# A change to a kernel

A Trainium2 kernel in raw Bass. Each change is traced through the code before it is run; then its result is given, and at the end why.

## The inputs

From the reference program:

~~~python
D_MODEL = 1024
BATCH = 1
SEQ = 256
DEPTH = 2
CTX_LEN = 256
GRID_W = 64
W_A = D_MODEL // 4
A_GROUPS = 4
A_CHUNK = 128
W_B = D_MODEL // 4
CONV_W = 3
HEAD_DIM = 64
W_C = D_MODEL // 2
N_HEADS = W_C // HEAD_DIM
N_KV = 2
WINDOW = 128
BLOCK = 128
MIX_WIDTH = W_A + W_B + W_C
ROPE_BASE = 10000.0
QUARTER = HEAD_DIM // 4
ATTN_SCALE = HEAD_DIM ** -0.5
EPS = 1e-6
SPLITS = (W_A, 2 * W_A, 2 * W_A + W_B, 2 * W_A + 2 * W_B, 2 * W_A + 3 * W_B,
          2 * W_A + 3 * W_B + W_C, 2 * W_A + 3 * W_B + W_C + N_KV * HEAD_DIM)
KV_START = 2 * W_A + 3 * W_B + W_C
IN_COLS = KV_START + 2 * N_KV * HEAD_DIM
N_EXPERTS = 16
N_GROUPS = 4
EXPERTS_PER_GROUP = N_EXPERTS // N_GROUPS
TOP_K = 2
D_EXPERT = 512
kernel_name = "hybrid_parallel_mixer_diffusion_trunk"
_drawn_inputs = setup_inputs
def setup_inputs(seed: int = 0) -> dict:
    key = jax.random.key(seed)
    ks = jax.random.split(key, 24)
    f32 = jnp.float32
    def nrm(k, shape, s):
        return jax.random.normal(k, shape, f32) * s
    return {
        "x": nrm(ks[0], (BATCH, SEQ, D_MODEL), 1.0),
        "c": nrm(ks[1], (BATCH, D_MODEL), 1.0),
        "ctx": nrm(ks[2], (BATCH, CTX_LEN, D_MODEL), 1.0),
        "c_ctx": nrm(ks[3], (D_MODEL,), 1.0),
        "w_mod": nrm(ks[4], (DEPTH, D_MODEL, 6 * D_MODEL), 0.5 * D_MODEL ** -0.5),
        "b_mod": nrm(ks[5], (DEPTH, 6 * D_MODEL), 0.02),
        "norm1_g": 1.0 + nrm(ks[6], (DEPTH, D_MODEL), 0.02),
        "norm2_g": 1.0 + nrm(ks[7], (DEPTH, D_MODEL), 0.02),
        "w_in": nrm(ks[8], (DEPTH, D_MODEL, IN_COLS), D_MODEL ** -0.5),
        "gmlp_g": 1.0 + nrm(ks[9], (DEPTH, W_A), 0.02),
        "w_s": nrm(ks[10], (DEPTH, A_GROUPS, A_CHUNK, A_CHUNK), A_CHUNK ** -0.5),
        "b_s": nrm(ks[11], (DEPTH, A_GROUPS, A_CHUNK), 0.02),
        "conv_w": nrm(ks[12], (DEPTH, CONV_W, W_B), CONV_W ** -0.5),
        "attn_sink": nrm(ks[13], (DEPTH, N_HEADS), 0.5),
        "w_out": nrm(ks[14], (DEPTH, MIX_WIDTH, D_MODEL), MIX_WIDTH ** -0.5),
        "router_w": nrm(ks[15], (D_MODEL, N_EXPERTS), D_MODEL ** -0.5),
        "router_b": nrm(ks[16], (N_EXPERTS,), 0.01),
        "w_gate": nrm(ks[17], (DEPTH, N_EXPERTS, D_MODEL, D_EXPERT), D_MODEL ** -0.5),
        "w_up": nrm(ks[18], (DEPTH, N_EXPERTS, D_MODEL, D_EXPERT), D_MODEL ** -0.5),
        "w_down": nrm(ks[19], (DEPTH, N_EXPERTS, D_EXPERT, D_MODEL), D_EXPERT ** -0.5),
        "final_g": 1.0 + nrm(ks[20], (D_MODEL,), 0.02),
    }
def setup_inputs(seed=0):
    import zlib
    import numpy as np
    out = dict(_drawn_inputs(seed))
    spreads = {}
    factors = {'gmlp_g': 6.049, 'b_s': 8.0, 'attn_sink': 21.756, 'final_g': 8.779}
    for name, (base, spread) in spreads.items():
        noise = np.random.default_rng([zlib.crc32(name.encode()), seed]).standard_normal(out[name].shape)
        drawn = base * np.exp(spread * noise) if base else spread * noise
        out[name] = __import__('jax').numpy.asarray(drawn.astype(out[name].dtype))
    for name, factor in factors.items():
        out[name] = (out[name] * factor).astype(out[name].dtype)
    return out
~~~

## The kernel

This version passes the check below. Parts that the changes do not touch are left out, as marked.

~~~python
from contextlib import ExitStack
import numpy as np
import concourse.bass as bass
from concourse import mybir
F32 = mybir.dt.float32
I32 = mybir.dt.int32
U32 = mybir.dt.uint32
ALU = mybir.AluOpType
ACT = mybir.ActivationFunctionType
AX = mybir.AxisListType.X
P = 128
MB = 1 << 20
# ... lines 13 to 15 left out
SLOTS = 64
# ... lines 17 to 19 left out
N_CONST = 664
R_BEFORE, R_ONES, R_PREFIX = 0, 128, 256
# ... lines 22 to 30 left out
    consts = np.concatenate([
        np.eye(P), cos2[0], cos2[1], sin2[0], sin2[1],
        np.where(j > i, MASKED, 0.0), np.where(i > j, MASKED, 0.0),
        (i % 32 == np.arange(16)), np.tile(np.arange(8), (P, 1)),
    ], axis=1).astype(np.float32)
# ... lines 36 to 38 left out
    before = (np.arange(n_experts)[None, :] < np.arange(n_experts + 1)[:, None]).reshape(1, -1)
# ... lines 40 to 42 left out
        self.sem, self.total = sem, total
    def at(self, layer, n):
        return layer * self.total + n
# ... lines 46 to 49 left out
        while self.flying and sum(n for n, _, _ in self.flying) + nbytes > self.limit:
# ... lines 51 to 56 left out
        self.eng, self.sem, self.n = eng, sem, 0
# ... lines 58 to 61 left out
    def link(self, ins):
        self.eng.wait_ge(self.sem, self.inc(ins))
def hybrid_trunk(nc, x, c, ctx, c_ctx, w_mod, b_mod, norm1_g, norm2_g, w_in, gmlp_g, w_s, b_s,
                 conv_w, attn_sink, w_out, router_w, router_b, w_gate, w_up, w_down, final_g,
                 consts, rconsts, out):
    DEPTH, D, _ = w_mod.shape
    KD = D // P
    W_A = gmlp_g.shape[1]
    A_GROUPS = w_s.shape[1]
    NH = attn_sink.shape[1]
    HD = 64
    NKV = 2
    W_C = NH * HD
    W_B = conv_w.shape[2]
# ... lines 76 to 78 left out
    IN_COLS = w_in.shape[2]
    KV2 = IN_COLS - COL_K
    SCALE = HD ** -0.5
    NE = w_gate.shape[1]
    FE = w_gate.shape[3]
    KF = FE // P
    NX, NALL = 2, 4
    MODW = 6 * D
    NTILE = 2 * NALL * P // SLOTS + NE
    NP = 6 * DEPTH
    HK = KD // 2
    MQ = D // 4
    FIRST = 4
    NT = [NALL if l < DEPTH - 1 else NX for l in range(DEPTH)]
    es = ExitStack()
    with es:
        def sb(name, shape, dt=F32):
            return es.enter_context(nc.sbuf_tensor(name, shape, dt))
        def sem(name):
            return es.enter_context(nc.semaphore(name))
        def lsem(name):
            return [sem(f"{name}_{l}") for l in range(DEPTH)]
        mod_d = nc.dram_tensor("mod_rows", [DEPTH, 2, MODW], F32).ap()
        hsort = nc.dram_tensor("h_by_expert", [NTILE * SLOTS, D], F32).ap()
        ysort = nc.dram_tensor("y_by_expert", [NTILE * SLOTS, D], F32).ap()
        SLOT = 2 * KD * FE + KF * D
        big = sb("weight_ring", [P, RING * SLOT])
        xres = sb("residual", [P, NALL, D])
        ybuf = sb("conv_y", [P, D])
        vbuf = sb("gmlp_v", [P, D])
        qkbuf = sb("qk_tokens", [P, NALL * (W_C + 256) + NALL * P])
        qtbuf = sb("q_k_transposed", [P, 4096])
        cst = sb("consts_sb", [P, N_CONST])
        mrow = sb("modulation_sums", [P, MQ])
        esum = sb("sink_minus_max", [P, NH])
        wst = sb("w_s_transposed", [P, A_GROUPS, P])
# ... lines 115 to 122 stand in the diff
        st = sb("row_stats", [P, 6, NALL + 1])
        mx = sb("score_max", [P, NH])
        nmx = sb("minus_max", [P, 2, NH])
        rsum = sb("prob_sum", [P, 2, NH])
        esink = sb("sink_prob", [P, NH])
        rden = sb("inverse_sum", [P, NH])
        posf = sb("slot_numbers_f", [P, 2, NALL])
        posi = sb("slot_numbers", [P, 2, NALL], I32)
# ... lines 131 to 148 left out
        def ht(l):
            return work(l, 0, 4096).rearrange("p (k t) -> p k t", k=KD)
# ... lines 151 to 156 left out
        sct = work(0, 9984, 256).rearrange("p (k m) -> p k m", k=KD)
# ... lines 158 to 160 left out
            return work(l, 10240 + 512 * i, 512)
        def probt(l, i):
            return work(l, 11264 + 512 * i, 512).rearrange("p (k q) -> p k q", k=4)
        def wmodbuf(m):
            a = KD * IN_COLS + (m % 2) * HK * D if m not in (2, 3) else 2 * SLOT + (m % 2) * HK * D
            return big[:, a:a + HK * D].rearrange("p (k n) -> p k n", k=HK)
        def ybuf2(t, k):
            a = 4096 + 1024 * (2 * (t % 3) + k)
            return big[:, a:a + 1024]
        rt0 = 8192
        def chosen_experts(l):
            return work(l, rt0 + 896, (NALL + 1) * NE)
# ... lines 173 to 175 left out
        qk = qkbuf[:, 0:NALL * QW].rearrange("p (t n) -> p t n", t=NALL)
# ... lines 177 to 179 left out
        rows = qtbuf[:, 0:P]
        ws_raw = qtbuf[:, P:P + 512].rearrange("p (h q) -> p h q", h=A_GROUPS)
        qT = qtbuf[:, 0:2048].rearrange("p (b t) -> p b t", b=4)
        kz = qtbuf[:, 2048:4096].rearrange("p (z v t) -> p z v t", z=2, v=NKV)
        h2 = qtbuf[:, :].rearrange("p (t n) -> p t n", t=NALL)
        hrow = qkbuf[0:SLOTS, 0:1024]
        hTe = qkbuf[:, 1024:1536].rearrange("p (k s) -> p k s", k=KD)
# ... lines 187 to 189 left out
        ysb = qkbuf[:, 2816:3328]
# ... lines 191 to 196 stand in the diff
        s_ctp = sem('s_c_transposed')
# ... lines 198 to 203 stand in the diff
        s_mtp = Stage(sem("s_mtp"), 1)
        s_mt = Stage(sem("s_mt"), 1)
        s_wsp = Stage(sem("s_wsp"), 1)
        s_wst = Stage(sem("s_wst"), 1)
        s_ss = Stage(sem("s_ss"), 4)
        s_hr = Stage(sem("s_hr"), 4)
# ... lines 210 to 215 stand in the diff
        s_pj = Stage(sem("s_proj"), 20)
# ... lines 217 to 227 left out
        s_nsink = Stage(sem("s_nsink"), 1)
# ... lines 229 to 289 left out
        def proj_jobs(l):
            jobs = [("q", t, "A") for t in range(NT[l])]
            jobs += [("kv", t, "V") for t in range(NALL)]
# ... lines 293 to 296 left out
        win_at = {"q": 0, "kv": W_C, "v": W_C + KV2, "c": W_C + KV2 + W_A, "z": W_C + KV2 + W_A + W_B,
                  "b": W_C + KV2 + W_A + 2 * W_B, "u": W_C + KV2 + W_A + 3 * W_B}
        MOD_JOBS = {0: 4, 1: 5, 2: 6, 3: 7, 5: 8, 7: 9, 9: 10, 11: 11, 12: 12, 13: 13, 14: 14, 15: 15,
# ... lines 300 to 306 stand in the diff
                   "z": (COL_Z, W_B), "b": (COL_B, W_B), "u": (COL_U, W_A)}
        def steps(l):
            return [(t, h) for t in range(NT[l]) for h in range(NH)]
        def keys(t):
            return (0, 512) if t < NX else (256, 256)
        def pt_engine(i):
# ... lines 313 to 321 stand in the diff
        @block.sync
        def _(sp):
            def load_mod(m):
                l, n, kh = m // 12, m // 2 % 6, m % 2
                if m >= FIRST:
                    sp.wait_ge(s_modpe, m - 1 if m > FIRST + 1 else FIRST)
                window.room(2 * MB)
                window.started(2 * MB, s_wm[m % 4], 16 * (m // 4 + 1))
                sp.dma_start(wmodbuf(m), w_mod[l, kh * HK * P:(kh + 1) * HK * P, n * D:(n + 1) * D]
                             .rearrange("(k p) n -> p k n", p=P)).then_inc(s_wm[m % 4], 16)
            def load_win(l, g):
                c0, n = cols_of[g]
                window.room(n * 4 * D)
                window.started(n * 4 * D, s_win[g].sem, s_win[g].at(l, 16))
                sp.dma_start(win(l, g), w_in[l, :, c0:c0 + n].rearrange("(k p) n -> p k n", p=P)).then_inc(s_win[g].sem, 16)
# ... lines 337 to 340 left out
            def load_small(l):
                sp.dma_start(ws_raw, w_s[l].rearrange("h p q -> p h q")).then_inc(s_small.sem, 16)
                for h in range(A_GROUPS):
                    r = 64 * (h % 2)
# ... lines 345 to 354 stand in the diff
                    for hf in range(2):
# ... lines 356 to 359 left out
            def load_expert(l, e, n):
                r = n % RING
                for i, (dst, src) in enumerate(expert_parts(l, e, n)):
# ... lines 363 to 365 left out
            def load_expert_looped(l, e, n, use):
                r, q = n % RING, (n - 1) % RING
                before = use if n > l else use - 1
                for i, (dst, src) in enumerate(expert_parts(l, e, n)):
                    if i < 3:
                        sp.wait_ge(s_we[q][i + 3], before * 16 + weights_at(l, q, 0))
# ... lines 372 to 393 stand in the diff
                for _ in range(3):
                    load_mod(m)
                    m += 1
            load_mod(m)
            for l in range(DEPTH):
                sp.wait_ge(s_pj.sem, s_pj.at(l, 2 * NT[l] + NALL + 4))
                load_expert(l, 0, l)
                if l == 0:
                    for m in range(20, 24):
                        load_mod(m)
                    sp.wait_ge(s_modpe, 24)
# ... lines 405 to 410 stand in the diff
                for s in range(NT[l] // 2):
# ... lines 412 to 414 left out
                sp.dma_start(vbuf[:, :], norm2_g[l].partition_broadcast(P)).then_inc(s_a2.sem, 16)
                sp.wait_ge(s_qtp.sem, s_qtp.at(l, NALL))
                sp.dma_start(work(l, 9216, 528), rconsts).then_inc(s_rc.sem, 16)
# ... lines 418 to 423 stand in the diff
                sp.wait_ge(s_scat.sem, s_scat.at(l, 32 * NT[l]))
                load_expert(l, 2, l + 2)
                if l + 1 < DEPTH:
                    load_small(l + 1)
# ... lines 428 to 447 left out
                else:
                    sp.wait_ge(s_scat.sem, s_scat.at(l, 32 * NT[l]))
                    sp.dma_start(qtbuf[:, 0:D], final_g.partition_broadcast(P)).then_inc(s_fg, 16)
            for t in range(NX):
                sp.wait_ge(s_fin, t + 1)
                sp.dma_start(out[0, t * P:(t + 1) * P, :], hr(DEPTH - 1, t)).then_inc(s_out, 16)
            sp.wait_ge(s_out, 16 * NX)
        @block.gpsimd
        def _(pool):
# ... lines 457 to 462 stand in the diff
                                       mrow[s:P:32, :], accum_op=ALU.add).then_inc(s_modw, 16)
            pl = Tally(pool, s_pl)
            def inv_root(dst, src, n):
                pl.link(nc.gpsimd.tensor_scalar(dst, src, 1.0 / n, EPS, ALU.mult, ALU.add))
# ... lines 467 to 474 stand in the diff
                for t in range(NALL):
# ... lines 476 to 481 stand in the diff
                    inv_root(st[:, 5, t:t + 1], st[:, 4, t:t + 1], W_A).then_inc(s_rv.sem, 1)
                if l == 0:
                    store_mod(range(4, 10))
# ... lines 485 to 488 left out
                    store_mod(range(10, 12))
                for t in range(NT[l]):
                    pool.wait_ge(s_ss2.sem, s_ss2.at(l, t + 1))
                    inv_root(st[:, 3, t:t + 1], st[:, 2, t:t + 1], D).then_inc(s_r2.sem, 1)
# ... lines 493 to 528 left out
            for t in range(NX):
                pool.wait_ge(s_ssf, t + 1)
                inv_root(st[:, 1, t:t + 1], st[:, 0, t:t + 1], D).then_inc(s_rf, 1)
        @block.scalar
        def _(act):
# ... lines 534 to 550 stand in the diff
                        if t == 1:
                            scale_low(l - 1, 2)
                        act.wait_ge(s_comb.sem, s_comb.at(l - 1, t + 1))
                    elif t in (0, NX):
                        act.wait_ge(s_x[t // NX], 16)
                    if t >= 2:
                        act.wait_ge(s_ta.sem, s_ta.at(l, 2 * (t - 1)))
                    nc.scalar.activation(hr(l, t % 2), xres[:, t, :], ACT.Square, accum_out=st[:, 0, t:t + 1]).then_inc(s_ss.sem, 1)
# ... lines 559 to 571 stand in the diff
                    bank = pb[n % 4]
                    N = NT[l] * P
                    if kind == "q":
                        ins = nc.scalar.copy(qk[:, i, 0:W_C], bank[:, :])
                    elif kind == "v":
                        ins = nc.scalar.activation(vt[:, i, :], bank[:, 0:W_A], ACT.Gelu_apprx_tanh)
                    elif kind == "c":
                        ins = nc.scalar.copy(cz(l)[:, i, 0:N], bank[:, 0:N])
                    elif kind == "b":
                        ins = nc.scalar.copy(mixt(l)[:, 2 + i, 0:N], bank[:, 0:N])
# ... lines 582 to 587 stand in the diff
                    act.wait_ge(s_qtp.sem, s_qtp.at(l, t + 1))
                    nc.scalar.copy(qT[:, :, t * P:(t + 1) * P], pb[4 + 2 * (t % 2)][:, :].rearrange("p (b t) -> p b t", b=4)).then_inc(s_qtA.sem, 1)
                S = steps(l)
                def copy_pt(i):
                    if i >= 0 and pt_engine(i) == "A":
# ... lines 593 to 596 left out
                        nc.scalar.copy(probt(l, i % 2)[:, 0:n // P, :], pb[6 + i % 2][:, 0:n].rearrange("p (k q) -> p k q", q=P)).then_inc(s_ptA.sem, 1)
# ... lines 598 to 600 left out
                for i, (t, h) in enumerate(S):
# ... lines 602 to 611 left out
                    nc.scalar.activation(prob(l, i % 2)[:, 0:n], pb[4 + i % 2][:, 0:n], ACT.Exp, bias=nmx[:, t % 2, h:h + 1],
                                         scale=SCALE, accum_out=rsum[:, t % 2, h:h + 1]).then_inc(s_ex.sem, 1)
# ... lines 614 to 624 left out
                for t in range(NT[l]):
# ... lines 626 to 632 left out
                    nc.scalar.copy(hr(l, t % 2)[:, 0:512], pb[4 + 2 * (t % 2)][:, :]).then_inc(s_h2A.sem, 1)
# ... lines 634 to 640 left out
                with act.Fori(0, total) as T:
# ... lines 642 to 646 left out
                    nc.scalar.copy(ysb, pb[4][:, :]).then_inc(s_y[l], 1)
# ... lines 648 to 653 left out
            l = DEPTH - 1
            for t in range(NX):
                act.wait_ge(s_comb.sem, s_comb.at(l, t + 1))
# ... lines 657 to 689 stand in the diff
                            copied = s_tA if hf == 0 else s_tV
                            pe.wait_ge(copied.sem, copied.at(l, t - 1))
                        for k in range(4):
# ... lines 693 to 704 stand in the diff
                            pe.wait_ge(s_pA.sem, s_pA.at(l, evacuated(J, n - 3, "A")))
                        else:
                            pe.wait_ge(s_pV.sem, s_pV.at(l, evacuated(J, n - 3, "V")))
                    N = cols_of[kind][1]
                    for k in range(KD):
                        if kind in ("q", "kv", "v"):
                            mm = pe.matmul(bank[:, 0:N], ht(l)[:, k, i * P:(i + 1) * P], win(l, kind)[:, k, :],
                                           start=(k == 0), stop=(k == KD - 1))
                        else:
# ... lines 714 to 719 stand in the diff
                    pe.wait_ge(s_mr, 10)
                for t in range(NALL):
                    if t < NX:
                        pe.wait_ge(s_rope.sem, s_rope.at(l, t + 1))
                    else:
                        pe.wait_ge(s_pV.sem, s_pV.at(l, NALL))
# ... lines 726 to 732 left out
                    for b in range(2):
                        mm = pe.transpose(pb[5 + 2 * (t % 2)][:, b * P:(b + 1) * P], qk[:, t, W_C + b * P:W_C + (b + 1) * P], ident)
                    mm.then_inc(s_qtp.sem, 1)
                pe.wait_ge(s_vn.sem, s_vn.at(l, NT[l]))
                pe.wait_ge(s_pA.sem, s_pA.at(l, evacuated(J, len(J), "A")))
                pe.wait_ge(s_pV.sem, s_pV.at(l, evacuated(J, len(J), "V")))
                for j in range(2):
                    for t in range(NT[l]):
                        for r in range(2):
                            h = 2 * j + r
                            mm = pe.matmul(pb[j][64 * r:64 * r + 64, t * P:(t + 1) * P], vt[:, t, h * 64:(h + 1) * 64], wst[:, h, :],
# ... lines 744 to 797 left out
                if l == 0:
                    pe.wait_ge(s_mr, NP)
# ... lines 800 to 805 left out
                def out_job(n):
# ... lines 807 to 809 left out
                    for k in range(KD):
                        mm = pe.matmul(pb[2 + n % 2][:, :], mixt(l)[:, k, t * P:(t + 1) * P], wout(l)[:, k, hf * 512:(hf + 1) * 512],
                                       start=(k == 0), stop=(k == KD - 1))
                    mm.then_inc(s_op.sem, 1)
                def turn_h2(t):
                    pe.wait_ge(s_h2.sem, s_h2.at(l, t + 1))
                    for hf in range(2):
# ... lines 817 to 819 left out
                        for k in range(4):
                            kk = 4 * hf + k
# ... lines 822 to 827 stand in the diff
                        pe.wait_ge(s_lqc.sem, s_lqc.at(l, t))
                    for k in range(KD):
                        j = k % 4
                        mm = pe.matmul(pb[0][32 * j:32 * j + NE, 0:P], rwb[:, k, :], hr(l, t % 2)[:, k * P:(k + 1) * P],
                                       start=(k < 4), stop=(k >= 4), tile_position=(0, 32 * j))
                    mm.then_inc(s_lq.sem, 1)
# ... lines 834 to 852 left out
                W = (NT[l] + 1) * NE
                pe.matmul(pb[1][:, 0:W], rc[:, R_BEFORE:R_BEFORE + P], chosen_experts(l)[:, 0:W], start=True, stop=False)
                for u in range(1, NT[l] + 1):
                    mm = pe.matmul(pb[1][:, u * NE:W], rc[:, R_ONES:R_ONES + P], chosen_experts(l)[:, 0:W - u * NE],
                                   start=False, stop=(u == NT[l]))
                mm.then_inc(s_pre.sem, 1)
                def turn_rows():
                    for k in range(KD):
                        mm = pe.transpose(pb[5][:, k * SLOTS:(k + 1) * SLOTS], hrow[:, k * P:(k + 1) * P], ident[0:SLOTS, 0:SLOTS])
                    mm.then_inc(s_hTp[l], 1)
                def tile(T, n):
# ... lines 864 to 895 left out
                    mm = down(1)
# ... lines 897 to 914 left out
        def _(dve):
# ... lines 916 to 918 left out
            def rows1(l, t):
                dve.wait_ge(s_r1.sem, s_r1.at(l, t + 1))
                V.tensor_scalar(hr(l, t % 2), xres[:, t, :], st[:, 1, t:t + 1], None, ALU.mult).then_inc(s_hr.sem, 1)
# ... lines 922 to 939 stand in the diff
                        if t + 1 >= 2:
# ... lines 941 to 953 stand in the diff
                        r3 = ropet(l).rearrange("p (h a b c) -> p h a b c", a=2, b=2, c=16)
                        sn = cst[:, C_SIN + t * HD:C_SIN + (t + 1) * HD].rearrange("p (a b c) -> p a b c", a=2, b=2)
                        cs = cst[:, C_COS + t * HD:C_COS + (t + 1) * HD]
                        nh = QW // HD
                        for a in range(2):
                            for b in range(2):
                                ins = V.tensor_tensor(r3[:, :, a, b, :], q3[:, :, a, 1 - b, :],
                                                      sn[:, a, b, :].unsqueeze(1).broadcast_to([P, nh, 16]), ALU.mult)
# ... lines 962 to 964 left out
                        V.tensor_tensor(qk[:, t, :], qk[:, t, :], ropet(l), ALU.add).then_inc(s_rope.sem, 1)
                        dve.wait_ge(s_rope.sem, s_rope.at(l, t + 1))
                def norm_v(t):
                    link(V.tensor_tensor(yc_flat[:, 0:W_A], vt[:, t, :], vt[:, t, :], ALU.mult))
                    V.tensor_reduce(st[:, 4, t:t + 1], yc_flat[:, 0:W_A], AX, ALU.add).then_inc(s_vs.sem, 1)
                    dve.wait_ge(s_rv.sem, s_rv.at(l, t + 1))
                    V.scalar_tensor_tensor(out=vt[:, t, :], in0=vt[:, t, :], scalar=st[:, 5, t:t + 1], in1=gvb[:, :],
                                           op0=ALU.mult, op1=ALU.mult).then_inc(s_vn.sem, 1)
# ... lines 973 to 1075 left out
                for t in range(NT[l]):
                    s = t // NX
                    g1 = cz(l).rearrange("p j t -> p (j t)") if s == 0 else ybuf[:, :]
                    for hf in range(2):
# ... lines 1080 to 1083 left out
                        V.tensor_tensor(tmp, pb[2 + n % 2][:, :], g1[:, half], ALU.mult).then_inc(s_og.sem, 1)
                        dve.wait_ge(s_og.sem, s_og.at(l, n + 1))
                        V.tensor_tensor(xres[:, t, half], xres[:, t, half], tmp, ALU.add).then_inc(s_ox.sem, 1)
# ... lines 1087 to 1092 left out
                W = NT[l] * NE
# ... lines 1094 to 1096 left out
                cmp_ = ra(8, 256)
                gsum, gone = ra(7)[:, 0:16], ra(7)[:, 16:32]
# ... lines 1099 to 1104 stand in the diff
                t3 = lambda ap: ap[:, 0:W].rearrange("p (t e) -> p t e", e=NE)
                def rank(dst, src, nb):
                    c4 = cmp_[:, 0:nb * 16].rearrange("p (b i j) -> p b i j", i=4, j=4)
                    v = src[:, 0:nb * 4].rearrange("p (b j) -> p b j", j=4)
                    for i in range(4):
                        if i > 0:
                            ins = V.tensor_tensor(c4[:, :, i, 0:i], v[:, :, i:i + 1].broadcast_to([P, nb, i]), v[:, :, 0:i], ALU.is_gt)
                        if i < 3:
                            ins = V.tensor_tensor(c4[:, :, i, i + 1:4], v[:, :, i:i + 1].broadcast_to([P, nb, 3 - i]), v[:, :, i + 1:4], ALU.is_ge)
# ... lines 1114 to 1122 left out
                V.scalar_tensor_tensor(out=chosen[:, 0:W].rearrange("p (b j) -> p b j", j=4), in0=kept[:, 0:W].rearrange("p (b j) -> p b j", j=4),
                                       scalar=2.0, in1=gone[:, 0:B].unsqueeze(2).broadcast_to([P, B, 4]),
                                       op0=ALU.is_lt, op1=ALU.mult).then_inc(s_msk.sem, 1)
# ... lines 1126 to 1164 left out
                with dve.Fori(0, total) as T:
                    for hf in range(2):
                        dve.wait_ge(s_si[l], T * 2 + (hf + 1))
                        V.tensor_tensor(ae[:, hf * 256:(hf + 1) * 256], sg[:, hf * 256:(hf + 1) * 256], pb[hf][SLOTS:P, 0:256],
                                        ALU.mult).then_inc(s_a[l], 1)
# ... lines 1170 to 1173 left out
                for t in range(NT[l]):
# ... lines 1175 to 1179 left out
                    link(V.tensor_tensor(lo, lo, g2, ALU.mult))
                    V.tensor_tensor(xres[:, t, :], xres[:, t, :], lo, ALU.add).then_inc(s_comb.sem, 1)
                    if l + 1 < DEPTH and 1 <= t <= 2:
                        rows1(l + 1, t - 1)
                dve.wait_ge(s_comb.sem, s_comb.at(l, NT[l]))
            l = DEPTH - 1
            dve.wait_ge(s_fg, 16)
            for t in range(NX):
# ... lines 1188 to 1201 stand in the diff
def kernel(**inputs):
# ... lines 1203 to 1221 left out
~~~

## The check

Each version is built for the chip and then run in the instruction-level simulator with its race detector on. The run must end, and the outputs must be finite and agree with the reference within bounds. A version can fail by a data race, a semaphore race, a deadlock, NaN or inf, wrong values, a read of memory that it has not written, or a refusal by the build. The simulator fills memory that was never written with NaN and refuses most reads of bytes that still belong to an earlier tile.

## Change 1, to the kernel above

~~~diff
--- before.py
+++ after.py
@@ -115,8 +115,11 @@
         bsb = sb("b_s_rows", [P, 2, P])
         gvb = sb("gmlp_g_rows", [P, W_A])
         rwb = sb("router_w_sb", [P, KD, NE])
-        mt = sb("modulation_columns", [P, P])
+        mt = sb("layer_columns", [P, 32])
+        modt = sb("shift_scale_columns", [P, DEPTH, 2, 2, KD])
+        sht = sb("norm1_shift", [P, 2, KD])
         a1t = sb("norm1_scale", [P, 2, KD])
+        a1s = sb("scale_with_bias", [P, 2, KD])
         sinkb = sb("sink_rows", [P, NH])
         nsink = sb("minus_sink", [P, NH])
         rbb = sb("router_b_rows", [P, NE])
@@ -191,6 +194,7 @@
         ident = cst[:, C_ID:C_ID + P]
         pb = [es.enter_context(nc.psum_tensor(f"bank{i}", [P, 512], F32)) for i in range(8)]
         s_const = sem('s_const')
+        s_rw = sem('s_router_weights')
         s_cvec = sem('s_cvec')
         s_x = [sem('s_x'), sem('s_ctx')]
         s_sctz = sem('s_sct_zeroed')
@@ -198,6 +202,7 @@
         s_sct = sem('s_sct')
         s_wm = [sem(f"s_wmod_{i}") for i in range(4)]
         s_binit, s_modpe, s_mr, s_modw = sem("s_bmod_rows"), sem("s_modpe"), sem("s_modcopied"), sem("s_modstored")
+        s_modt, s_modtc = sem("s_modturned"), sem("s_modturned_copied")
         s_esum = Stage(sem("s_sink_minus_max"), 4)
         s_row = Stage(sem("s_rows"), 48)
         s_small = Stage(sem("s_small"), 112)
@@ -210,6 +215,7 @@
         s_ta = Stage(sem("s_ta"), 8)
         s_tA = Stage(sem("s_tA"), 4)
         s_tV = Stage(sem("s_tV"), 4)
+        s_hmA, s_hmV = sem("s_modulatedA"), sem("s_modulatedV")
         GROUPS = ['q', 'kv', 'v', 'c', 'z', 'b', 'u']
         s_win = {g: Stage(sem(f's_win_{g}'), 16) for g in GROUPS}
         s_wout = Stage(sem("s_wout"), 16)
@@ -300,7 +306,13 @@
                     16: 16, 17: 17, 18: 18, 19: 19}
         MOD_STEPS = {3: 20, 7: 21, 11: 22, 15: 23}
         def mod_bank(piece):
-            return pb[(4 if piece < 10 else 2) + piece % 2]
+            return pb[(0 if piece < 2 else 4 if piece < 10 else 2) + piece % 2]
+        def turned(piece):
+            return piece % 6 < 2
+        def n_turned(upto):
+            return sum(turned(n) for n in range(upto))
+        def n_stored(upto):
+            return sum(not turned(n) for n in range(upto))
         def evacuated(jobs, upto, eng):
             return sum(1 for j in jobs[:upto] if j[2] == eng)
         cols_of = {"q": (COL_Q, W_C), "kv": (COL_K, KV2), "v": (COL_V, W_A), "c": (COL_C, W_B),
@@ -313,9 +325,8 @@
             return "A" if i % 2 == 0 else "V"
         def pt_count(i, eng):
             return i // 2 + 1 if eng == "A" else (i + 1) // 2
-        MTC = {(part, s): s * 16 + n * 8 for s in range(2) for n, part in enumerate(["sh1", "sc1"])}
-        MT_N1, MT_CONV = 32, 40
-        N_ROWS = 46
+        MT_BIAS, MT_N1, MT_CONV = 0, 2 * KD, 3 * KD
+        N_ROWS = 3 * KD + 6
         def mod_part(l, s, n):
             return mod_d[l, s, n * D:(n + 1) * D].partition_broadcast(P)
         block = es.enter_context(nc.Block())
@@ -345,10 +356,9 @@
                     sp.dma_start(bsb[r:r + 64, h // 2, :], b_s[l, h].partition_broadcast(64)).then_inc(s_small.sem, 16)
                 sp.dma_start(gvb[:, :], gmlp_g[l].partition_broadcast(P)).then_inc(s_small.sem, 16)
                 sp.dma_start(sinkb[:, :], attn_sink[l].partition_broadcast(P)).then_inc(s_small.sem, 16)
-                sp.wait_ge(s_modw, 32 * (6 * l + 2))
-                sp.dma_start(rows[0:32, :], mod_d[l, :, 0:2 * D].rearrange("s (r p) -> s r p", p=P)).then_inc(s_row.sem, 16)
-                sp.dma_start(rows[32:40, :], norm1_g[l].rearrange("(k p) -> k p", p=P)).then_inc(s_row.sem, 16)
-                sp.dma_start(rows[40:46, :], conv_w[l].rearrange("w (j p) -> (w j) p", p=P)).then_inc(s_row.sem, 16)
+                sp.dma_start(rows[0:MT_N1, :], b_mod[l, 0:2 * D].rearrange("(r p) -> r p", p=P)).then_inc(s_row.sem, 16)
+                sp.dma_start(rows[MT_N1:MT_CONV, :], norm1_g[l].rearrange("(k p) -> k p", p=P)).then_inc(s_row.sem, 16)
+                sp.dma_start(rows[MT_CONV:N_ROWS, :], conv_w[l].rearrange("w (j p) -> (w j) p", p=P)).then_inc(s_row.sem, 16)
             window = Window(sp, 4 * MB)
             def expert_parts(l, e, n):
                 for w, d, k in ((w_gate, wgate(n), KD), (w_up, wup(n), KD), (w_down, wdown(n), KF)):
@@ -372,22 +382,24 @@
                     else:
                         sp.wait_ge(s_we[r][i - 3], use * 16 + weights_at(l, r, 0))
                     sp.dma_start(dst, src).then_inc(s_we[r][i], 16)
-            sp.dma_start(cst[:, :], consts).then_inc(s_const, 16)
             crow = work(0, 9216, 128)
             sp.dma_start(crow[0:KD, :], c.rearrange("a (k p) -> (a k) p", p=P)).then_inc(s_cvec, 16)
             sp.dma_start(crow[KD:2 * KD, :], c_ctx.rearrange("(k p) -> k p", p=P)).then_inc(s_cvec, 16)
-            sp.dma_start(rwb[:, :, :], router_w.rearrange("(k p) n -> p k n", p=P)).then_inc(s_const, 16)
-            sp.dma_start(rbb[:, :], router_b.partition_broadcast(P)).then_inc(s_const, 16)
-            for m in range(FIRST):
-                load_mod(m)
+            sp.dma_start(cst[:, :], consts).then_inc(s_const, 16)
+            sp.dma_start(xres[:, 0:NX, :], x.rearrange("a (t p) d -> p (a t) d", p=P)).then_inc(s_x[0], 16)
+            sp.dma_start(xres[:, NX:NALL, :], ctx.rearrange("a (t p) d -> p (a t) d", p=P)).then_inc(s_x[1], 16)
+            load_mod(0)
+            load_mod(1)
+            load_small(0)
+            load_mod(2)
+            load_mod(3)
+            load_win(0, "q")
             for l in range(DEPTH):
                 for s in range(2):
                     sp.dma_start(mod_d[l, s, :], b_mod[l, :]).then_inc(s_binit, 16)
-            sp.dma_start(xres[:, 0:NX, :], x.rearrange("a (t p) d -> p (a t) d", p=P)).then_inc(s_x[0], 16)
-            sp.dma_start(xres[:, NX:NALL, :], ctx.rearrange("a (t p) d -> p (a t) d", p=P)).then_inc(s_x[1], 16)
-            load_win(0, "q")
             load_win(0, "kv")
-            load_small(0)
+            sp.dma_start(rwb[:, :, :], router_w.rearrange("(k p) n -> p k n", p=P)).then_inc(s_rw, 16)
+            sp.dma_start(rbb[:, :], router_b.partition_broadcast(P)).then_inc(s_rw, 16)
             m = FIRST
             for g in GROUPS[2:]:
                 load_win(0, g)
@@ -405,6 +417,7 @@
                     load_wout(0)
                 sp.wait_ge(s_pj.sem, s_pj.at(l, len(proj_jobs(l))))
                 sp.wait_ge(s_conv.sem, s_conv.at(l, 1))
+                sp.wait_ge(s_modw, 32 * n_stored(6 * l + 5))
                 for s in range(NT[l] // 2):
                     dst = cz(l).rearrange("p j t -> p (j t)") if s == 0 else ybuf[:, :]
                     sp.dma_start(dst, mod_part(l, s, 2)).then_inc(s_g1.sem, 16)
@@ -418,6 +431,7 @@
                 sp.wait_ge(s_op.sem, s_op.at(l, 2 * NT[l]))
                 load_expert(l, 1, l + 1)
                 sp.wait_ge(s_h2.sem, s_h2.at(l, NT[l]))
+                sp.wait_ge(s_modw, 32 * n_stored(6 * l + 6))
                 for s in range(NT[l] // 2):
                     sp.dma_start(vbuf[:, :] if s == 0 else ybuf[:, :], mod_part(l, s, 5)).then_inc(s_g2.sem, 16)
                 sp.wait_ge(s_pos.sem, s_pos.at(l, 1))
@@ -457,6 +471,8 @@
             nc.gpsimd.memset(work(0, 9984, 256), 0.0).then_inc(s_sctz, 1)
             def store_mod(pieces):
                 for n in pieces:
+                    if turned(n):
+                        continue
                     pool.wait_ge(s_mr, n + 1)
                     for s in range(2):
                         pool.dma_start(mod_d[n // 6, s, (n % 6) * D:(n % 6 + 1) * D].rearrange("(j n) -> j n", j=4),
@@ -467,8 +483,6 @@
                 return nc.gpsimd.tensor_tensor(dst, dst, half, ALU.pow)
             half = st[:, 5, NALL:NALL + 1]
             pl.link(nc.gpsimd.memset(half, -0.5))
-            pool.wait_ge(s_binit, 64)
-            store_mod(range(2))
             for l in range(DEPTH):
                 if l == 0:
                     nc.gpsimd.memset(qtbuf[:, 2048:4096], 0.0).then_inc(s_kz.sem, 1)
@@ -476,6 +490,7 @@
                     pool.wait_ge(s_ss.sem, s_ss.at(l, t + 1))
                     inv_root(st[:, 1, t:t + 1], st[:, 0, t:t + 1], D).then_inc(s_r1.sem, 1)
                 if l == 0:
+                    pool.wait_ge(s_binit, 64)
                     store_mod(range(2, 4))
                 for t in range(NT[l]):
                     pool.wait_ge(s_vs.sem, s_vs.at(l, t + 1))
@@ -534,17 +549,31 @@
             ac = Tally(act, s_ac)
             def copy_mod(piece):
                 act.wait_ge(s_modpe, 2 * piece + 2)
-                if piece:
-                    act.wait_ge(s_modw, 32 * piece)
+                if piece and turned(piece - 1):
+                    act.wait_ge(s_modt, n_turned(piece))
+                elif piece:
+                    act.wait_ge(s_modw, 32 * n_stored(piece))
                 nc.scalar.copy(mrow[:, :], mod_bank(piece)[:, 0:MQ]).then_inc(s_mr, 1)
+            def columns1(l, t):
+                act.wait_ge(s_ta.sem, s_ta.at(l, 2 * t + 1))
+                bank, s = pb[4 + (2 * t) % 4], t // NX
+                if l == 0:
+                    ins = nc.scalar.copy(ht(l)[:, 0:HK, t * P:(t + 1) * P], bank[:, :].rearrange("p (k t) -> p k t", k=HK))
+                else:
+                    for k in range(HK):
+                        ins = nc.scalar.activation(ht(l)[:, k, t * P:(t + 1) * P], bank[:, k * P:(k + 1) * P], ACT.Identity,
+                                                   scale=a1t[:, s, k:k + 1], bias=sht[:, s, k:k + 1])
+                ins.then_inc(s_tA.sem, 1)
+            def copy_turned(piece):
+                act.wait_ge(s_modt, n_turned(piece + 1))
+                nc.scalar.copy(modt[:, piece // 6, piece % 6, :, :].rearrange("p s (j b) -> p s j b", b=2),
+                               mod_bank(piece)[:, 0:2 * P].rearrange("p (b j s) -> p s j b", b=2, j=4)[:, 0:2]).then_inc(s_modtc, 1)
             def scale_low(l, t):
                 act.wait_ge(s_yg[t % 3].sem, s_yg[t % 3].at(l, 32 * (t // 3 + 1)))
                 nc.scalar.activation(ybuf2(t, 0), ybuf2(t, 0), ACT.Copy, scale=wtk[:, 0, t:t + 1]).then_inc(s_yl.sem, 1)
             act.wait_ge(s_sctz, 1)
             act.wait_ge(s_ctp, 1)
             nc.scalar.activation(sct[:, :, 0:2], pb[0][:, 0:16].rearrange("p (s k) -> p k s", s=2), ACT.Silu).then_inc(s_sct, 1)
-            copy_mod(0)
-            copy_mod(1)
             for l in range(DEPTH):
                 for t in range(NALL):
                     if l > 0:
@@ -559,13 +588,26 @@
                     if t == 1:
                         if l > 0:
                             scale_low(l - 1, 3)
-                        act.wait_ge(s_mt.sem, s_mt.at(l, 1))
+                            act.wait_ge(s_mt.sem, s_mt.at(l, 1))
                     if t >= 1:
-                        norm1_evac(nc, act, l, t - 1, s_ta, s_tA, pb, ht(l), a1t, mt, MTC, NX)
-                norm1_evac(nc, act, l, NALL - 1, s_ta, s_tA, pb, ht(l), a1t, mt, MTC, NX)
+                        columns1(l, t - 1)
+                columns1(l, NALL - 1)
+                if l == 0:
+                    for piece in range(2):
+                        copy_mod(piece)
+                        copy_turned(piece)
+                    act.wait_ge(s_mt.sem, s_mt.at(l, 1))
+                    act.wait_ge(s_tA.sem, s_tA.at(l, NALL))
+                    for s in range(2):
+                        for k in range(HK):
+                            h = ht(l)[:, k, s * NX * P:(s + 1) * NX * P]
+                            ins = nc.scalar.activation(h, h, ACT.Identity, scale=a1t[:, s, k:k + 1], bias=sht[:, s, k:k + 1])
+                        ins.then_inc(s_hmA, 1)
+                turning = None
                 for n, (kind, i, eng) in enumerate(proj_jobs(l)):
                     if l == 0 and MOD_JOBS.get(n - 1, 0) % 2 == 1:
                         copy_mod(MOD_JOBS[n - 1] // 2)
+                        turning = MOD_JOBS[n - 1] // 2
                     if eng != "A":
                         continue
                     act.wait_ge(s_pj.sem, s_pj.at(l, n + 1))
@@ -582,6 +624,9 @@
                     else:
                         ins = nc.scalar.activation(mixt(l)[:, i, 0:N], bank[:, 0:N], ACT.Gelu_apprx_tanh)
                     ins.then_inc(s_pA.sem, 1)
+                    if l == 0 and turning is not None and turned(turning):
+                        copy_turned(turning)
+                    turning = None
                 if l == 0:
                     copy_mod(9)
                 for t in range(NT[l]):
@@ -657,33 +702,36 @@
                 nc.scalar.activation(hr(l, t), xres[:, t, :], ACT.Square, accum_out=st[:, 0, t:t + 1]).then_inc(s_ssf, 1)
         @block.tensor
         def _(pe):
-            pe.wait_ge(s_const, 48)
+            pe.wait_ge(s_const, 16)
             pe.wait_ge(s_cvec, 32)
             pe.transpose(pb[0][:, 0:16], work(0, 9216, 128)[0:16, :], ident[0:16, 0:16]).then_inc(s_ctp, 1)
-            pe.wait_ge(s_sct, 1)
             def modulate(m):
                 piece, kh = m // 2, m % 2
                 pe.wait_ge(s_wm[m % 4], 16 * (m // 4 + 1))
                 if kh == 0 and piece >= 2:
                     pe.wait_ge(s_mr, piece - 1)
+                    pe.wait_ge(s_modtc, n_turned(piece - 1))
                 for k in range(HK):
                     for j in range(4):
                         mm = pe.matmul(mod_bank(piece)[32 * j:32 * j + 32, 0:MQ], sct[:, kh * HK + k, :],
                                        wmodbuf(m)[:, k, j * MQ:(j + 1) * MQ],
                                        start=(kh == 0 and k == 0), stop=(kh == 1 and k == HK - 1), tile_position=(0, 32 * j))
                 mm.then_inc(s_modpe, 1)
-            for m in range(FIRST):
-                modulate(m)
+            def turn_mod(piece):
+                pe.wait_ge(s_mr, piece + 1)
+                for b in range(2):
+                    mm = pe.transpose(mod_bank(piece)[:, b * P:(b + 1) * P], mrow[:, b * P:(b + 1) * P], ident)
+                mm.then_inc(s_modt, 1)
             for l in range(DEPTH):
                 J = proj_jobs(l)
-                pe.wait_ge(s_row.sem, s_row.at(l, 48))
-                pe.transpose(pb[2][:, 0:N_ROWS], rows[0:N_ROWS, :], ident[0:N_ROWS, 0:N_ROWS]).then_inc(s_mtp.sem, 1)
-                pe.wait_ge(s_small.sem, s_small.at(l, 16 * 7))
-                for h in range(A_GROUPS):
-                    mm = pe.transpose(pb[3][:, h * P:(h + 1) * P], ws_raw[:, h, :], ident)
-                mm.then_inc(s_wsp.sem, 1)
-                pe.wait_ge(s_mr, 2)
-                for t in range(NALL):
+                def turn_small():
+                    pe.wait_ge(s_row.sem, s_row.at(l, 48))
+                    pe.transpose(pb[2][:, 0:N_ROWS], rows[0:N_ROWS, :], ident[0:N_ROWS, 0:N_ROWS]).then_inc(s_mtp.sem, 1)
+                    pe.wait_ge(s_small.sem, s_small.at(l, 16 * 7))
+                    for h in range(A_GROUPS):
+                        mm = pe.transpose(pb[3][:, h * P:(h + 1) * P], ws_raw[:, h, :], ident)
+                    mm.then_inc(s_wsp.sem, 1)
+                def turn_h1(t):
                     pe.wait_ge(s_hr.sem, s_hr.at(l, t + 1))
                     for hf in range(2):
                         if t >= 2:
@@ -693,12 +741,36 @@
                             kk = 4 * hf + k
                             mm = pe.transpose(pb[4 + (2 * t + hf) % 4][:, k * P:(k + 1) * P], hr(l, t % 2)[:, kk * P:(kk + 1) * P], ident)
                         mm.then_inc(s_ta.sem, 1)
-                pe.wait_ge(s_tA.sem, s_tA.at(l, NALL))
-                pe.wait_ge(s_tV.sem, s_tV.at(l, NALL))
-                pe.wait_ge(s_mt.sem, s_mt.at(l, 1))
-                pe.wait_ge(s_wst.sem, s_wst.at(l, 1))
+                def inputs_ready(t):
+                    if l == 0:
+                        pe.wait_ge(s_hmA, t // NX + 1)
+                        pe.wait_ge(s_hmV, t // NX + 1)
+                    else:
+                        pe.wait_ge(s_tA.sem, s_tA.at(l, t + 1))
+                        pe.wait_ge(s_tV.sem, s_tV.at(l, t + 1))
+                if l == 0:
+                    for t in range(NALL):
+                        turn_h1(t)
+                    turn_small()
+                    pe.wait_ge(s_sct, 1)
+                    for m in range(FIRST):
+                        modulate(m)
+                        if m % 2 == 1:
+                            turn_mod(m // 2)
+                else:
+                    turn_small()
+                    turn_h1(0)
+                    turn_h1(1)
                 for n, (kind, i, _) in enumerate(J):
                     bank = pb[n % 4]
+                    if n == 0:
+                        pe.wait_ge(s_mt.sem, s_mt.at(l, 1))
+                    if n == 3:
+                        pe.wait_ge(s_wst.sem, s_wst.at(l, 1))
+                    if n < 2 * NALL:
+                        inputs_ready(i)
+                    elif kind == "c" and i == 0:
+                        inputs_ready(NT[l] - 1)
                     pe.wait_ge(s_win[kind].sem, s_win[kind].at(l, 16))
                     if n >= 4:
                         if J[n - 4][2] == "A":
@@ -714,6 +786,10 @@
                             mm = pe.matmul(bank[:, 0:NT[l] * P], win(l, kind)[:, k, i * P:(i + 1) * P],
                                            ht(l)[:, k, 0:NT[l] * P], start=(k == 0), stop=(k == KD - 1))
                     mm.then_inc(s_pj.sem, 1)
+                    if l == 0 and MOD_JOBS.get(n - 1, 0) % 2 == 1 and turned(MOD_JOBS[n - 1] // 2):
+                        turn_mod(MOD_JOBS[n - 1] // 2)
+                    if l > 0 and n < 2:
+                        turn_h1(n + 2)
                     if l == 0 and n in MOD_JOBS:
                         modulate(MOD_JOBS[n])
                 if l == 0:
@@ -822,6 +898,7 @@
                             mm = pe.transpose(pb[4 + 2 * (t % 2) + hf][:, k * P:(k + 1) * P], h2[:, t, kk * P:(kk + 1) * P], ident)
                         mm.then_inc(s_h2p.sem, 1)
                 def logits(t):
+                    pe.wait_ge(s_rw, 32)
                     pe.wait_ge(s_h2A.sem, s_h2A.at(l, t + 1))
                     pe.wait_ge(s_h2V.sem, s_h2V.at(l, t + 1))
                     if t >= 1:
@@ -922,18 +999,22 @@
             for l in range(DEPTH):
                 J = proj_jobs(l)
                 N = NT[l] * P
-                dve.wait_ge(s_mtp.sem, s_mtp.at(l, 1))
-                link(V.tensor_copy(mt[:, 0:N_ROWS], pb[2][:, 0:N_ROWS]))
-                for s in range(2):
-                    c0 = MTC["sc1", s]
-                    ins = V.scalar_tensor_tensor(out=a1t[:, s, :], in0=mt[:, c0:c0 + KD], scalar=1.0, in1=mt[:, MT_N1:MT_N1 + KD],
-                                                 op0=ALU.add, op1=ALU.mult)
-                ins.then_inc(s_mt.sem, 1)
-                dve.wait_ge(s_mt.sem, s_mt.at(l, 1))
-                dve.wait_ge(s_wsp.sem, s_wsp.at(l, 1))
-                V.tensor_copy(wst[:, :, :], pb[3][:, :].rearrange("p (h q) -> p h q", h=A_GROUPS)).then_inc(s_wst.sem, 1)
-                V.tensor_scalar(nsink[:, :], sinkb[:, :], -1.0, None, ALU.mult).then_inc(s_nsink.sem, 1)
-                if l == 0:
+                def layer_columns():
+                    dve.wait_ge(s_mtp.sem, s_mtp.at(l, 1))
+                    link(V.tensor_copy(mt[:, 0:N_ROWS], pb[2][:, 0:N_ROWS]))
+                    dve.wait_ge(s_wsp.sem, s_wsp.at(l, 1))
+                    V.tensor_copy(wst[:, :, :], pb[3][:, :].rearrange("p (h q) -> p h q", h=A_GROUPS)).then_inc(s_wst.sem, 1)
+                    V.tensor_scalar(nsink[:, :], sinkb[:, :], -1.0, None, ALU.mult).then_inc(s_nsink.sem, 1)
+                    both = lambda a: mt[:, a:a + KD].unsqueeze(1).broadcast_to([P, 2, KD])
+                    dve.wait_ge(s_modtc, n_turned(6 * l + 2))
+                    link(V.tensor_tensor(a1s[:, :, :], modt[:, l, 1, :, :], both(MT_BIAS + KD), ALU.add))
+                    link(V.tensor_tensor(sht[:, :, :], modt[:, l, 0, :, :], both(MT_BIAS), ALU.add))
+                    V.scalar_tensor_tensor(out=a1t[:, :, :], in0=a1s[:, :, :], scalar=1.0, in1=both(MT_N1),
+                                           op0=ALU.add, op1=ALU.mult).then_inc(s_mt.sem, 1)
+                    dve.wait_ge(s_mt.sem, s_mt.at(l, 1))
+                if l > 0:
+                    layer_columns()
+                else:
                     rows1(l, 0)
                 for t in range(NALL):
                     if t + 1 < NALL and (l == 0 or t + 1 >= 2):
@@ -941,13 +1022,23 @@
                             dve.wait_ge(s_ta.sem, s_ta.at(l, 2 * t))
                         rows1(l, t + 1)
                     dve.wait_ge(s_ta.sem, s_ta.at(l, 2 * t + 2))
-                    s = t // NX
-                    for k in range(4):
-                        kk = 4 + k
-                        b0 = MTC["sh1", s] + kk
-                        ins = V.tensor_scalar(ht(l)[:, kk, t * P:(t + 1) * P], pb[4 + (2 * t + 1) % 4][:, k * P:(k + 1) * P],
-                                              a1t[:, s, kk:kk + 1], mt[:, b0:b0 + 1], ALU.mult, ALU.add)
+                    bank, s = pb[4 + (2 * t + 1) % 4], t // NX
+                    if l == 0:
+                        ins = V.tensor_copy(ht(l)[:, HK:KD, t * P:(t + 1) * P], bank[:, :].rearrange("p (k t) -> p k t", k=HK))
+                    else:
+                        for k in range(HK):
+                            kk = HK + k
+                            ins = V.tensor_scalar(ht(l)[:, kk, t * P:(t + 1) * P], bank[:, k * P:(k + 1) * P],
+                                                  a1t[:, s, kk:kk + 1], sht[:, s, kk:kk + 1], ALU.mult, ALU.add)
                     ins.then_inc(s_tV.sem, 1)
+                if l == 0:
+                    layer_columns()
+                    dve.wait_ge(s_tV.sem, s_tV.at(l, NALL))
+                    for s in range(2):
+                        for kk in range(HK, KD):
+                            h = ht(l)[:, kk, s * NX * P:(s + 1) * NX * P]
+                            ins = V.tensor_scalar(h, h, a1t[:, s, kk:kk + 1], sht[:, s, kk:kk + 1], ALU.mult, ALU.add)
+                        ins.then_inc(s_hmV, 1)
                 def rope(t):
                     if t < NX:
                         q3 = qk[:, t, :].rearrange("p (h a b c) -> p h a b c", a=2, b=2, c=16)
@@ -1099,6 +1190,7 @@
                 nt_e, red = ra(12)[:, 16:32], ra(12)[:, 32:64]
                 start_ = ra(13)[:, 0:NE + 1]
                 pref = qkbuf[:, 0:(NE + 1) * NE]
+                dve.wait_ge(s_rw, 32)
                 V.memset(cmp_, 0.0)
                 link(V.memset(chosen[:, W:W + NE], 0.0))
                 dve.wait_ge(s_sig.sem, s_sig.at(l, 1))
@@ -1188,14 +1280,6 @@
                 dve.wait_ge(s_rf, t + 1)
                 V.scalar_tensor_tensor(out=hr(l, t), in0=xres[:, t, :], scalar=st[:, 1, t:t + 1], in1=qtbuf[:, 0:D],
                                        op0=ALU.mult, op1=ALU.mult).then_inc(s_fin, 1)
-def norm1_evac(nc, act, l, t, s_ta, s_tA, pb, ht, a1t, mt, mtc, nx):
-    act.wait_ge(s_ta.sem, s_ta.at(l, 2 * t + 1))
-    s = t // nx
-    for k in range(4):
-        b0 = mtc["sh1", s] + k
-        ins = nc.scalar.activation(ht[:, k, t * P:(t + 1) * P], pb[4 + (2 * t) % 4][:, k * P:(k + 1) * P], ACT.Identity,
-                                   scale=a1t[:, s, k:k + 1], bias=mt[:, b0:b0 + 1])
-    ins.then_inc(s_tA.sem, 1)
 _INS = ["x", "c", "ctx", "c_ctx", "w_mod", "b_mod", "norm1_g", "norm2_g", "w_in", "gmlp_g", "w_s", "b_s", "conv_w",
         "attn_sink", "w_out", "router_w", "router_b", "w_gate", "w_up", "w_down", "final_g"]
 _OUTS = [((1, 256, 1024), "float32")]
~~~

### Trace

1. Hunks in diff order.
- Buffers: `mt` shrinks from 128 to 32 columns; `modt` (DEPTH·2·2·KD = 64), `sht` (16) and `a1s` (16) are added.
- Semaphores: `s_rw`, `s_modt`, `s_modtc`, `s_hmA` and `s_hmV` are added.
- `mod_bank` puts pieces 0 and 1 in `pb[0]` and `pb[1]`; `turned`, `n_turned` and `n_stored` are added; the `mt` layout becomes bias 0:16, norm1 16:24, conv 24:30.
- sync: `load_small` reads `b_mod` instead of `mod_d`; the start order changes; `s_modw` waits are added before the `mod_part` loads; router loads move to `s_rw`.
- Pool: `store_mod` skips turned pieces, and the `s_binit` wait moves.
- ACT: `columns1` and `copy_turned` are added; layer 0 evacuates raw columns to `ht(0)` and modulates in place later.
- PE: layer 0 runs all `turn_h1(t)`, then `turn_small`, then `modulate(0..3)`; layer 1 interleaves `turn_h1` with jobs.
- DVE: `layer_columns` is added; layer 0 copies raw and modulates later; `s_rw` gains a wait. `norm1_evac` is removed.

2. Space. The old `mt` held 128 columns. The new names hold 32+64+16+16 = 128 columns. The total does not change.

3. Column layout. After `modulate`, row 32j+s of `mrow` holds columns j·256 to j·256+255 of source s. `turn_mod` puts element b·128+p of that row at partition p, column b·128+32j+s. `copy_turned` reads it as (b j s), keeps s in 0:2, and writes k = 2j+b of `modt`. Element k·128+p equals j·256+b·128+p, so the layout is right. Bias rows r = 0..15 are shift k 0..7 and scale k 0..7, which match `MT_BIAS` and `MT_BIAS + KD`.

4. Does bank reuse at layer 0 hold? `pb[0]` is read by the Silu activation, and `pe.wait_ge(s_sct, 1)` precedes `modulate(0)`. Job 0 overwrites `pb[0]` only after `s_mt`. `layer_columns` increments `s_mt` after waiting for `s_modtc` = n_turned(2) = 2. Jobs 0 and 1 are covered. Job 2 writes `pb[2]`, whose copy to `mt` is linked before `s_mt`; job 3 waits for `s_wst`. Piece 2 writes `pb[4]` after job 0, which waited for `s_hmA` ≥ 1 and `s_hmV` ≥ 1, and those follow waits on `s_tA` and `s_tV` at 4. These banks close.

5. Does reuse of `mrow` hold? For piece 1, `copy_mod` waits for `s_modt` 1, so the transposes of piece 0 have read `mrow`. For piece 2 it waits for n_turned(2) = 2. For piece 3, piece 2 is stored, so it waits for `s_modw` 32·n_stored(3) = 32. For piece 8 the wait is n_turned(8) = 4. The counts agree with the producers.

6. Is there a cycle at layer 1? Job 0 needs `s_tA` and `s_tV` at 1, which need `turn_h1(0)`, issued earlier. `turn_h1(2)` after job 0 needs `s_hr` 3. DVE's `rows1(1, 2)` needs `s_ta` 2 and `s_r1` 3, and both are reachable. ACT's `columns1(1, 2)` waits for `s_ta` 5, given by `turn_h1(2)`. No cycle appears.

7. What storage does the early evacuation to `ht(0)` write? `ht(l)` is `work(l, 0, 4096)`. The body of `work` is left out, but its place is fixed by printed sizes. `SLOT` = 2·8·512 + 4·1024 = 12288 words. The last work item printed, `probt`, ends at 11264+1024 = 12288, exactly one slot. The other named buffers leave no room for a separate 48 KiB: `residual` 4096, `conv_y` and `gmlp_v` 2048, `qkbuf` 3584, `qtbuf` 4096, and a ring of three slots 36864 words, against about 53248 usable words per partition by the Trainium skill's SBUF page. So `work` lies inside `weight_ring`.

8. Which slot is it? `load_expert(l, 0, l)` fills slot 0 at l = 0 once 16 of the 20 projection jobs are done, and `load_expert(l, 1, l + 1)` fills slot 1 after the output projection. Slot l+2 is filled only after `s_scat`, once the work data is finished with. At layer 0 that is slot 2, words 24576:36864. This also fits IN_COLS = 2048: `win(0)` takes 16384 words, and the two ordinary `wmodbuf` buffers take 16384:24576, ending at 2·SLOT.

9. Where do loads 2 and 3 go? `wmodbuf(m)` uses `2 * SLOT + (m % 2) * HK * D` for `m in (2, 3)`. With HK·D = 4096, load 2 fills 24576:28672 and load 3 fills 28672:32768, work offsets 0:8192. They stop short of `crow` at 9216 and `sct` at 9984. Load 2 therefore covers the 4096 words of `ht(0)`. Even with another internal order, a 4096-word `ht` could not fit into slot 2 outside both loads, since `sct` sits in the remaining 4096.

10. What ordered these before? The old PE stream ran `modulate(0..3)` before any `turn` transpose, and ACT waited for `s_mt`, whose rows came from stored modulation. Thus `ht(0)` was written only after the matmuls of loads 2 and 3 had read their weights. The diff leaves `wmodbuf` untouched and takes that order away.

11. What orders them now? sync issues `load_mod(2)` with no engine wait because m < FIRST; `window.room` only limits bytes in flight, so with 2 MB each and a 4 MB limit, load 2 starts once earlier loads land. ACT's `columns1(0, 0)` waits only for `s_ta` 1, then writes `ht(0)[:, 0:HK, 0:128]`. DVE waits for `s_ta` 2 and writes `ht(0)[:, HK:KD, 0:128]`. `s_ta` comes from PE transposes that depend on `s_hr` and `s_const`, with no wait on `s_wm[2]`. No wait joins that DMA write and these engine writes.

12. Is there a late wait that closes it? PE reads load 2 after `s_wm[2]` in `modulate(2)`, behind all four `turn_h1` calls. Waits in `turn_h1` for t ≥ 2 even require ACT's and DVE's writes to `ht(0)` for tiles 0 and 1 first. So `modulate(2)` always comes after some of these writes. The last tile's copies can also overlap PE's reads of `wmodbuf(2)`. On any schedule either weights or hidden columns are spoilt, and the accesses are unordered.

13. The remaining places are quieter. `s_rw` at 32 covers both router loads before `logits` and the DVE router code. `s_const` at 16 now covers only the constants. n_stored(5) = 3 gives `s_modw` 96 before the first gate load at layer 0, and piece 2 is stored by then.

14. Weighing. The bank counts, layout and layer 1 order hold. The fault is the aliasing of `wmodbuf(2)` with `ht(0)`, met early at layer 0 and present on every schedule. Values would also be wrong, but the race detector should meet the unordered DMA and engine writes first. The forecast is a data race.

Verdict before the run: it fails with a data race (chance of passing: 4 in 100).

### Result

The version failed with a data race.

~~~text
RaceCondition: Single-core race (core 0)
WRITE(weight_ring) without proper synchronization with prior op WRITE(weight_ring) which is Activation instruction #4, but this WRITE is only synchronized with Activation instructions through #0. The current op is SDMA packets on HWDGE queue of SP (qSPDynamicHW) engines 0,1,2,3,4,5,6,7,8,9,10,11,12,13,14,15 (#17 on engine 0).
Prior Instruction I-977 : ACT TensorCopy wait:S[s_ta]>=1 out=[dt.float32@weight_ring_set+24576:[[36864, 128], [512, 4], [1, 128]]] in=[dt.float32@bank4_set:[[512, 128], [1, 512]]]  update:S[s_tA]++1
Current Instruction I-70 :  SP DMACopy wait:S[s_wmod_0]>=16 out=[dt.float32@weight_ring_set+24576:[[36864, 128], [1024, 4], [1, 1024]]] in=[dt.float32@in_w_mod_dram_set+1024:[[6144, 128], [786432, 4], [1, 1024]]] queue=qSPDynamicHW mode=Copy oob_is_err=True cce_op=AluOpType.bypass single_packet=False ant_dge_precooked=True  update:S[s_wmod_2]+=16
~~~

## Trying a fix

Steps 9 to 12 found this fault. The message's prior write is ACT's copy (I-977) after `s_ta` 1 at word 24576 of `weight_ring`; its current write is SP's DMA (I-70) signalling `s_wmod_2`. A repair must give modulation loads 2 and 3 idle words before `s_modpe` 4.

~~~diff
--- before.py
+++ after.py
@@ -166,5 +166,5 @@
             return work(l, 11264 + 512 * i, 512).rearrange("p (k q) -> p k q", k=4)
         def wmodbuf(m):
-            a = KD * IN_COLS + (m % 2) * HK * D if m not in (2, 3) else 2 * SLOT + (m % 2) * HK * D
+            a = (KD * IN_COLS if m not in (2, 3) else KD * win_at["c"]) + (m % 2) * HK * D
             return big[:, a:a + HK * D].rearrange("p (k n) -> p k n", k=HK)
         def ybuf2(t, k):
~~~

Loads 2 and 3 move to words 8192:16384, likely the c, z, b and u blocks of layer 0. `load_mod(4)`, issued before `load_win(0, "c")`, waits for `s_modpe` 4, so PE has read both loads before those words are refilled. No space is added, and the early hidden writes stay in slot 2. The risks are the left-out body of `win`, the place of `hr`, and a second ordering fault in this large change. A pass is the likelier result. Chance of passing: 77 in 100.

The patched version deadlocked.

~~~text
DeadlockException: Deadlock detected!
simulate(): machine quiescent with 41 timeline(s) still parked — deadlock:
  The program has branches, so an instruction said to be still to come may never run.
  Core 0: PE is stuck at I-2129 (Matmult, kernel.py:716): s_modtur
~~~

### A second try, on top of the first

The weight-ring race no longer shows; a fault that it hid does. The message, cut at `s_modtur`, has PE parked at a Matmult, likely the wait on `s_modtc` in `modulate`. ACT sets `turning = 6` at job 14. The jobs z, likely 14 and 15, belong to DVE, so `continue` skips `copy_turned(6)`; job 16 then sets `turning = 7` and piece 6 is lost. `s_modtc` receives its increments for pieces 0, 1 and 7 only, while `modulate(18)` wants `n_turned(8)` = 4. The line `if eng != "A":` before the new tail copy sets this off. A repair can copy the pending piece before ACT skips a job. The skip itself is the right place: PE issues `turn_mod` after that same job, and every earlier ACT evacuation already stands ahead.

~~~diff
--- before.py
+++ after.py
@@ -610,4 +610,7 @@
                         turning = MOD_JOBS[n - 1] // 2
                     if eng != "A":
+                        if turning is not None and turned(turning):
+                            copy_turned(turning)
+                        turning = None
                         continue
                     act.wait_ge(s_pj.sem, s_pj.at(l, n + 1))
~~~

Piece 6 is copied at job 14 and piece 7 at job 16, so `s_modtc` reaches 3 and 4 before the waits of `modulate(16)` and `modulate(18)`, and layer 1's `layer_columns` gets its 4. At job 14 PE needs only evacuations up to job 10, already issued, so the new wait closes no cycle. The left-out job order and faults later in the run remain the risk. A pass is likely. Chance of passing: 86 in 100.

The patched version passed the check.

The run confirms the two hunks together; the first alone deadlocked, the second was not run alone, and nothing was run on a chip. The patch cures both faults and gives up only some freedom: ACT waits for the transpose at job 14. The block places and job order were guessed. "A repair must give" is too strong: delaying the evacuation, by running `modulate(0..3)` before the `turn_h1` calls as the old order did, would order it too. Load 3 missed `ht(0)`, so moving load 2 alone would end the reported race; the place of `hr` is left out, so it is not shown whether load 3 met it. `if eng != "A":` is unchanged; change 1 added the tail copy.

## Why change 1 failed

The deciding rule, from the race message, is that two writes of the same words need an order. Before the change, ACT wrote `ht(0)` after `s_mt`, whose rows needed `s_modw` 64, hence pieces 0 and 1, whose loads PE had then read.

The second fault's rule is that work held over in one variable must be done before the variable is set again, or its increment never comes.

A chip would be harmed by the first: PE reads load 2 only after tiles 0 and 1 are evacuated, so either the weights or the columns are overwritten. This is from the code; it was not run on a chip.

The trace in hindsight. The forecast was right. Steps 9 to 12 decided it.

One phrase in step 11 is false: "load 2 starts once earlier loads land". With 2 MB loads and a 4 MB limit only load 0 must land, and the message shows just `S[s_wmod_0]>=16`; load 1 may still be in flight. In step 12, "The last tile's copies can also overlap PE's reads of `wmodbuf(2)`" holds only for DVE's copy: `turn_mod(0)`, ahead of `modulate(2)` on PE, waits for `s_mr` 1, which ACT gives after its last `columns1`.

Steps 7 and 8 inferred the place of `work` and the three-slot ring from left-out lines. The message bears out both: row stride 36864 and offset 24576. The counts recomputed in steps 2, 4, 5, 6 and 13 hold.

The trace did not follow `turning` past a job that is not ACT's, so it missed the deadlock that the race hid. Step 5 checked the counts but not that each `copy_turned` is reached, and step 6's "No cycle appears" did not test it. The first try with its ring hunk alone deadlocked; the patched version, which also copies at the skip, passed.

To carry over. When a change moves writes to a reused buffer ahead of the step that used to precede them, compute the word range of every other view of that storage and find the wait that now orders each overlapping access, DMA or engine, against the moved writes. When it also holds work over in a variable, follow that variable through every `continue`.
